# A change to a kernel

A Trainium2 kernel in raw Bass. Each change is traced through the code before it is run; then its result is given, and at the end why.

## The inputs

From the reference program:

~~~python
D_MODEL = 1024
BATCH = 1
SEQ = 512
DEPTH = 2
DEC_BATCH = 8
DEC_SEQ = 16
PAST_LEN = 128
CHUNK = 64
QBLOCK = 128
PLE_DIM = 256
H_RET = 8
DK_RET = D_MODEL // H_RET
DV_RET = 2 * DK_RET
RET_QK = H_RET * DK_RET
RET_V = H_RET * DV_RET
RET_IN = 2 * RET_QK + 2 * RET_V
H_SB = 16
HD_SB = D_MODEL // H_SB
D_FF = 2816
N_RET_LAYERS = (DEPTH + 1) // 2
N_SB_LAYERS = DEPTH // 2
ROPE_BASE = 10000.0
EPS = 1e-6
GN_EPS = 1e-5
kernel_name = 'retnet_stickbreaking_macaron_stream_step'
F32 = jnp.float32
_drawn_inputs = setup_inputs
def setup_inputs(seed: int = 0) -> dict:
    key = jax.random.key(seed)
    ks = jax.random.split(key, 24)
    def nrm(k, shape, scale):
        return jax.random.normal(k, shape, F32) * scale
    def gain(k, shape):
        return 1.0 + 0.02 * jax.random.normal(k, shape, F32)
    return {
        'x_prompt': nrm(ks[0], (BATCH, SEQ, D_MODEL), 1.0),
        'x_sample': nrm(ks[1], (DEC_BATCH, DEC_SEQ, D_MODEL), 1.0),
        'p_prompt': nrm(ks[2], (DEPTH, BATCH, SEQ, PLE_DIM), 1.0),
        'p_sample': nrm(ks[3], (DEPTH, DEC_BATCH, DEC_SEQ, PLE_DIM), 1.0),
        'state_ret': nrm(ks[4], (N_RET_LAYERS, DEC_BATCH, H_RET, DK_RET, DV_RET), 0.5),
        'cache_sb_k': nrm(ks[5], (N_SB_LAYERS, DEC_BATCH, PAST_LEN, H_SB, HD_SB), 1.0),
        'cache_sb_v': nrm(ks[6], (N_SB_LAYERS, DEC_BATCH, PAST_LEN, H_SB, HD_SB), 1.0),
        'norm_ffn_a': gain(ks[7], (DEPTH, D_MODEL)),
        'w_ffn_a_gu': nrm(ks[8], (DEPTH, D_MODEL, 2 * D_FF), D_MODEL ** -0.5),
        'w_ffn_a_down': nrm(ks[9], (DEPTH, D_FF, D_MODEL), D_FF ** -0.5),
        'norm_mix': gain(ks[10], (DEPTH, D_MODEL)),
        'ret_w_in': nrm(ks[11], (N_RET_LAYERS, D_MODEL, RET_IN), D_MODEL ** -0.5),
        'ret_w_out': nrm(ks[12], (N_RET_LAYERS, RET_V, D_MODEL), RET_V ** -0.5),
        'sb_w_qkv': nrm(ks[13], (N_SB_LAYERS, D_MODEL, 3 * H_SB * HD_SB), D_MODEL ** -0.5),
        'sb_w_out': nrm(ks[14], (N_SB_LAYERS, H_SB * HD_SB, D_MODEL), (H_SB * HD_SB) ** -0.5),
        'norm_ffn_b': gain(ks[15], (DEPTH, D_MODEL)),
        'w_ffn_b_gu': nrm(ks[16], (DEPTH, D_MODEL, 2 * D_FF), D_MODEL ** -0.5),
        'w_ffn_b_down': nrm(ks[17], (DEPTH, D_FF, D_MODEL), D_FF ** -0.5),
        'norm_ple': gain(ks[18], (DEPTH, D_MODEL)),
        'ple_w_gate': nrm(ks[19], (DEPTH, D_MODEL, D_MODEL), D_MODEL ** -0.5),
        'ple_w_proj': nrm(ks[20], (DEPTH, PLE_DIM, D_MODEL), PLE_DIM ** -0.5),
        'norm_final': gain(ks[21], (D_MODEL,)),
    }
def setup_inputs(seed=0):
    import zlib
    import numpy as np
    out = dict(_drawn_inputs(seed))
    spreads = {}
    factors = {'norm_ffn_a': 4.548,
     'norm_ffn_b': 6.433,
     'norm_ple': 64.0,
     'norm_final': 7.512,
     'cache_sb_k': 8.0,
     'cache_sb_v': 4.305}
    for name, (base, spread) in spreads.items():
        noise = np.random.default_rng([zlib.crc32(name.encode()), seed]).standard_normal(out[name].shape)
        drawn = base * np.exp(spread * noise) if base else spread * noise
        out[name] = __import__('jax').numpy.asarray(drawn.astype(out[name].dtype))
    for name, factor in factors.items():
        out[name] = (out[name] * factor).astype(out[name].dtype)
    return out
~~~

## The kernel

This version passes the check below. Parts that the changes do not touch are left out, as marked.

~~~python
import concourse.bass as bass
from concourse import mybir
from contextlib import ExitStack
P = 128
D = 1024
KT = D // P
SEQ, STREAMS, STEP = 512, 8, 16
TOK = SEQ + STREAMS * STEP
TT = TOK // P
HALF = TOK // 2
H_RET, DV = 8, 256
H_SB, HD = 16, 64
PAIRS = H_SB * HD // P
D_FF = 2816
PIECES = (8, 8, 6)
assert sum(PIECES) * P == D_FF
FFN_SLOTS = sum(2 * nf + KT for nf in PIECES)
RET_SLOTS, SB_SLOTS, PLE_SLOTS = 64, 32, 10
N_SLOTS = 4 * FFN_SLOTS + RET_SLOTS + SB_SLOTS + 2 * PLE_SLOTS
# ... lines 20 to 27 stand in the diff
                 f"Tv{_h}0", f"SC{_h}", f"g{_h}0", f"Tv{_h}1", f"g{_h}1", f"KV{_h}", f"OS{_h}", f"OP{_h}",
                 f"SS{_h}0", f"SS{_h}1"]
# ... lines 30 to 45 stand in the diff
    def __init__(self, phases):
        self.of = []
        n = fill = unit = fed = g = ple = 0
        for i, ph in enumerate(phases):
            self.of.append(dict(i=i, kind=ph, n=n, fill=fill, unit=unit, fed=fed, g=g, ple=ple, norm=i,
                                ss=3 if ph == "sb" else unit % 4,
                                last=i == len(phases) - 1,
# ... lines 53 to 55 left out
            fills = {"ffn": FFN_SLOTS, "ret": 4 * len(RET_USES), "sb": SB_FILLS, "ple": 16}[ph]
# ... lines 57 to 60 left out
        self.n, self.fill, self.unit, self.fed = n, fill, unit, fed
def trunk(nc, phases, xT, pT, gains, wst, ones_d, ident_d, negtri_d, cs_d, dec_d, rmask_d, smask_d, gpow_d,
          bmask_d, bcap_d, st_d, kc_d, vc_d, y_o, stp_o, sts_o, k_o, v_o):
    F, R = mybir.dt.float32, mybir.dt.float32r
# ... lines 65 to 69 left out
    with ctx:
        def sb(name, shape, dt=F, on=ctx):
            return on.enter_context(nc.sbuf_tensor(name, shape, dt))
# ... lines 73 to 80 left out
        rstd = sb("rstd", [P, TOK])
# ... lines 82 to 92 left out
        y_hi = sb("y_hi", [P, 4, TOK], R)
        y_lo = sb("y_lo", [P, 4, TOK], R)
# ... lines 95 to 115 left out
        with ExitStack() as s:
            negtri = sb("negtri", [P, 2, P], F, s)
            tri = sb("tri", [P, 2, P], R, s)
# ... lines 119 to 124 stand in the diff
            kc = sb("kc", [P, 2, STREAMS, P], F, s)
            vc = sb("vc", [P, 2, STREAMS, P], F, s)
            e = sb("e", [P, 2, ZC], F, s)
            l_hi = sb("l_hi", [P, 2, ZC], R, s)
            l_lo = sb("l_lo", [P, 2, ZC], R, s)
        ps = ctx.enter_context(nc.psum_tensor("ps", [P, 8, 512], F))
        def sem(name):
            return ctx.enter_context(nc.semaphore(name))
        s_raw = [sem(f"s_raw{r}") for r in range(4)]
        s_const, s_x, s_p = sem("s_const"), sem("s_x"), sem("s_p")
        s_ret_in, s_dec, s_s0 = sem("s_ret_in"), sem("s_dec"), sem("s_s0")
        s_sb_in, s_kv = sem("s_sb_in"), [sem("s_kv0"), sem("s_kv1")]
        s_y_out = [sem(f"s_y_out{k}") for k in range(4)]
        s_stp_out, s_sts_out = sem("s_stp_out"), sem("s_sts_out")
# ... lines 139 to 144 stand in the diff
        s_swap, s_stp, s_sts, s_groot, s_yhi = sem("s_swap"), sem("s_stp"), sem("s_sts"), sem("s_groot"), sem("s_yhi")
        s_soft, s_lhi, s_att = sem("s_soft"), sem("s_lhi"), sem("s_att")
        s_free = sem("s_free")
        s_wlo, s_xlo, s_rstd, s_glo, s_plo = sem("s_wlo"), sem("s_xlo"), sem("s_rstd"), sem("s_glo"), sem("s_plo")
        s_sr, s_pm, s_xup, s_out = sem("s_sr"), sem("s_pm"), sem("s_xup"), sem("s_out")
        s_rt, s_rot, s_kvs, s_aggr, s_gn, s_ylo = (sem(n) for n in ("s_rt", "s_rot", "s_kvs", "s_aggr", "s_gn", "s_ylo"))
        s_sp, s_llo, s_cap = sem("s_sp"), sem("s_llo"), sem("s_cap")
        s_apart = sem("s_apart")
        s_ssum, s_rd, s_km, s_qm = sem("s_ssum"), sem("s_rd"), sem("s_km"), sem("s_qm")
        s_stp_kept, s_k_kept, s_v_kept = sem("s_stp_kept"), sem("s_k_kept"), sem("s_v_kept")
        def apart(eng):
            eng.sem_inc(s_apart, 1)
        def halves(ap):
            return ap.rearrange("p (b c) -> p b c", b=2)
        def acc(u):
# ... lines 160 to 169 stand in the diff
        def slot_cols(kind, m):
            if kind == "ffn" and m >= FFN_SLOTS - KT:
                return PIECES[2] * P
            return D
        def next_cols(c, m):
            total = {"ffn": FFN_SLOTS, "ret": RET_SLOTS, "sb": SB_SLOTS, "ple": PLE_SLOTS}[c["kind"]]
# ... lines 176 to 181 stand in the diff
            sp.dma_start(gain[:], gains).then_inc(s_const, 16)
            sp.dma_start(ones[:], ones_d).then_inc(s_const, 16)
            sp.dma_start(ident[:], ident_d).then_inc(s_const, 16)
            for k in range(KT):
                sp.dma_start(x[:, k, :], xT[k]).then_inc(s_x, 16)
            def load(c, m, i=0, per=0, cols=D):
# ... lines 188 to 190 left out
                sp.dma_start(raw[:, r, 0:cols], wst[n, :, 0:cols]).then_inc(s_raw[r], 16)
# ... lines 192 to 207 left out
                sp.wait_ge(s_out, CREDIT + d + 1)
                sp.dma_start(y_o[d], scr[:, d % 4, :]).then_inc(s_y_out[d % 4], 16)
            for s in s_y_out:
# ... lines 211 to 217 stand in the diff
                    for h in range(2):
                        last = nc.tensor.matmul(out[:, h, :], a, b[:, HALF * h:HALF * (h + 1)],
                                                start=start and q == 0, stop=stop and q == 2,
                                                skip_group_check=True)
                return last
            def project(c, m, i, per, u, blocks, src_hi, src_lo, before=None):
                p = (c["n"] + m) % 2
                for b, (wb, xb) in enumerate(blocks):
                    if before is not None:
                        before(b)
                    last = mm3(acc(u), w_hi[:, p, wb * P:(wb + 1) * P], w_lo[:, p, wb * P:(wb + 1) * P],
                               src_hi[:, xb, :], src_lo[:, xb, :], b == 0, b == len(blocks) - 1)
                last.then_inc(s_fill, 1)
            def sum_squares(c):
                u = c["ss"]
                pe.wait_ge(s_ssum, CREDIT + c["fed"] + KT)
                for h in range(2):
                    last = nc.tensor.matmul(acc(u)[:, h, :], ones[:], ssum[:, HALF * h:HALF * (h + 1)],
                                            start=True, stop=True)
                last.then_inc(s_ss, 1)
            def fed(c):
                return lambda b: pe.wait_ge(s_xlo, CREDIT + c["fed"] + b + 1)
            def ffn(c):
# ... lines 241 to 245 left out
                for nf_at, nf in enumerate(PIECES):
                    def body(i, m=m):
                        for j in range(4):
                            first = isinstance(i, int) and i == 0 and nf_at == 0
# ... lines 250 to 290 left out
            def ret(c):
# ... lines 292 to 295 left out
                def body(i):
                    for idx, use in enumerate(uses):
# ... lines 298 to 320 left out
                        if use[:2] == "Tk":
                            pe.wait_ge(s_rot, CREDIT + 2 * h + 2)
                            for t in range(TT):
                                last = nc.tensor.transpose(f[:, t * P:(t + 1) * P], kf[:, t * P:(t + 1) * P], ident[:])
                        elif use[:2] == "Tv":
                            j = int(use[3])
                            pe.wait_ge(s_free, CREDIT + o + uses.index(f"v{hh}{j}") + len(uses) * i + 1)
                            for t in range(TT):
                                last = nc.tensor.transpose(
                                    f[:, t * P:(t + 1) * P], vt_o[:, j * TOK + t * P:j * TOK + (t + 1) * P], ident[:])
                        elif use[:2] == "SC":
                            for t in range(TT):
                                last = nc.tensor.matmul(f[:, t * P:(t + 1) * P], kf[:, t * P:(t + 1) * P],
                                                        qf[:, t * P:(t + 1) * P], start=True, stop=True)
                        elif use[:2] == "KV":
                            pe.wait_ge(s_free, CREDIT + o + uses.index(f"Tv{hh}1") + len(uses) * i + 1)
                            for t in range(4):
                                last = nc.tensor.matmul(f[:, t * DV:(t + 1) * DV], kn[:, t, :], vn[:, t, :],
                                                        start=True, stop=True)
                        elif use[:2] == "OS":
# ... lines 341 to 345 left out
                            last = nc.tensor.matmul(f[:, 0:DV], sc[:, 4, :], vn[:, 4, :], start=False, stop=True)
                        elif use[:2] == "OP":
                            pe.wait_ge(s_kvs, CREDIT + 3 * h + 3)
                            for t in range(4):
                                last = nc.tensor.matmul(f[:, t * DV:(t + 1) * DV], sc[:, t, :], vn[:, t, :],
                                                        start=True, stop=t == 0)
                                if t:
                                    last = nc.tensor.matmul(f[:, t * DV:(t + 1) * DV], qf[:, t * P:(t + 1) * P],
                                                            sp_[:, t - 1, :], start=False, stop=True)
                        elif use[:2] == "SS":
                            pe.wait_ge(s_km, CREDIT + h + 1)
                            half = int(use[3])
                            for s in range(4):
                                last = nc.tensor.matmul(f[:, s * DV:(s + 1) * DV], km[:, 4 * half + s, :], vn[:, 4, :],
                                                        start=True, stop=True)
                        elif use[:2] == "TO":
                            j = int(use[3])
                            pe.wait_ge(s_free, CREDIT + o + uses.index(f"OP{hh}") + len(uses) * i + 1)
                            for t in range(TT):
                                last = nc.tensor.transpose(f[:, t * P:(t + 1) * P],
                                                           vt_o[:, t * DV + j * P:t * DV + (j + 1) * P], ident[:])
                        last.then_inc(s_fill, 1)
                with pe.Fori(0, 3) as i:
                    body(i)
                body(3)
# ... lines 371 to 376 stand in the diff
                        par = r % 2
                        if kind not in "ZR":
                            pe.wait_ge(s_free, CREDIT + frees + units(uses, use) - 2)
                        if kind in "qkvwy":
                            half = "ab".index(use[2])
                            slot, blocks, src = slots(kind, r)
# ... lines 383 to 386 left out
                            cols = slice(HALF * half, HALF * (half + 1))
                            for n, (wb, xb) in enumerate(blocks):
# ... lines 389 to 391 left out
                                for q, (a, b) in enumerate(((wh, hi), (wh, lo), (wl, hi))):
                                    last = nc.tensor.matmul(ps[:, half, 0:HALF], a, b[:, xb, cols],
                                                            start=n == 0 and q == 0,
                                                            stop=n == len(blocks) - 1 and q == 2)
                            last.then_inc(s_fill, 1)
                            continue
                        f = flat(0)
                        if kind == "T":
                            pe.wait_ge(s_free, CREDIT + frees + units(uses, f"v{r}b"))
                            for k in range(TT):
# ... lines 402 to 453 stand in the diff
                    return "qkv".index(kind), whole, "x"
                def body_slots(kind, r):
                    if kind == "w":
                        return 9 + r // 4, [(2 * (r % 4) + k, k) for k in range(2)], "y"
                    return 3 * r + "qkv".index(kind), whole, "x"
                def last_slots(kind, r):
                    if kind in "yw":
                        return 6 + "yw".index(kind), [(r, "yw".index(kind))], "y"
# ... lines 462 to 473 left out
        def _(act):
# ... lines 475 to 477 left out
            def split_hi(c, m, i, per, fill):
                cols = next_cols(c, m)
# ... lines 480 to 568 left out
                    def fill(use):
                        return c["fill"] + uses.index(use) + n_u * i + 1
# ... lines 571 to 614 left out
            def stick(c):
                act.wait_ge(s_sb_in, 48)
                nc.scalar.activation(tri[:], negtri[:], ACT.Copy).then_inc(s_tri, 1)
                root(c)
                nc.scalar.preload_act_table_set("natural_log_exp_and_others")
                def soft(hh, pair, k, filled):
                    if k == 0:
                        act.wait_ge(s_fill, CREDIT + filled)
                        nc.scalar.activation(e[:, hh, :], zf(hh), ACT.Abs).then_inc(s_soft, 1)
                        return
                    act.wait_ge(s_soft, CREDIT + 6 * pair + 2 * (k - 1) + hh + 1)
                    if k == 1:
                        nc.scalar.activation(e[:, hh, :], e[:, hh, :], ACT.Exp, scale=-1.0).then_inc(s_soft, 1)
                    else:
                        nc.scalar.activation(e[:, hh, :], e[:, hh, :], ACT.Ln, bias=1.0).then_inc(s_soft, 1)
                def soft_rest(pair):
                    for k in (1, 2):
# ... lines 632 to 646 stand in the diff
                    split_hi(c, slot, t, 8, fill(f"q{r}b"))
                    lhi(2 * t + a, 0)
                    lhi(2 * t + a, 1)
                    split_hi(c, slot + 1, t, 8, fill(f"k{r}b"))
# ... lines 651 to 659 stand in the diff
                for m, name in enumerate("qkv"):
                    split_hi(c, m, 0, 0, fills + SB_PRE.index(f"{name}0b") + 1)
                soft(0, 0, 0, fills + SB_PRE.index("ZA0") + 1)
                soft(1, 0, 0, fills + SB_PRE.index("ZB0") + 1)
                soft_rest(0)
                fills += len(SB_PRE)
                with act.Fori(0, SB_STEPS) as t:
                    before = fills + len(SB_BODY) * t
                    section(SB_BODY, before, 3, t, 1, 0)
                    section(SB_BODY, before, 6, t, 2, 1)
                    split_hi(c, 9, t, 8, before + SB_BODY.index("w3b") + 1)
                    split_hi(c, 10, t, 8, before + SB_BODY.index("w7b") + 1)
                fills += len(SB_BODY) * SB_STEPS
                t = SB_STEPS
                section(SB_LAST, fills, 3, t, 1, 0)
                lhi(2 * t + 1, 0)
                lhi(2 * t + 1, 1)
# ... lines 677 to 684 stand in the diff
                split_hi(c, 7 + 8 * t, 0, 0, fills + SB_LAST.index("w7b") + 1)
            act.wait_ge(s_const, 48)
            for n in range(2):
                act.wait_ge(s_raw[n], 16)
                nc.scalar.activation(w_hi[:, n, :], raw[:, n, :], ACT.Copy).then_inc(s_whi, 1)
# ... lines 690 to 696 left out
        def _(pool):
            for s in (s_ssum, s_rd, s_km, s_qm, s_stp_kept, s_k_kept, s_v_kept):
                pool.sem_inc(s, CREDIT)
            def add_squares(fed, norm):
                for d in range(KT):
                    pool.wait_ge(s_sq, CREDIT + fed + d + 1)
                    if d == 0:
                        pool.wait_ge(s_ss, CREDIT + norm)
# ... lines 705 to 764 left out
            def stick(c):
                o = c["unit"] + 1
                pool.wait_ge(s_fill, CREDIT + c["fill"])
                pool.dma_start(negtri[:], negtri_d).then_inc(s_sb_in, 16)
                pool.dma_start(bmask[:], bmask_d).then_inc(s_sb_in, 16)
                pool.dma_start(bcap[:], bcap_d).then_inc(s_sb_in, 16)
                def load(pair, par):
                    pool.dma_start(kc[:, par, :, :], kc_d[pair]).then_inc(s_kv[par], 16)
                    pool.dma_start(vc[:, par, :, :], vc_d[pair]).then_inc(s_kv[par], 16)
                def store(pair, par, k_free, v_free):
                    pool.wait_ge(s_free, CREDIT + k_free)
                    apart(pool)
                    pool.dma_start(k_o[pair], bk[:, par, :]).then_inc(s_k_out, 16)
                    pool.wait_ge(s_k_out, 16 * pair + 16)
# ... lines 779 to 781 left out
                    pool.dma_start(v_o[pair], bvt[:]).then_inc(s_v_out, 16)
                    pool.wait_ge(s_v_out, 16 * pair + 16)
# ... lines 784 to 787 left out
                o += units(SB_PRE)
                fills = c["fill"] + len(SB_PRE)
                with pool.Fori(0, SB_STEPS) as t:
                    for r, a in ((1, 0), (2, 1)):
                        store(2 * t + r, r % 2, o + units(SB_BODY, f"k{r}b") + units(SB_BODY) * t,
                              o + units(SB_BODY, f"v{r}b") + units(SB_BODY) * t)
                        pool.wait_ge(s_fill, CREDIT + fills + SB_BODY.index(f"AB{a}") + 1 + len(SB_BODY) * t)
                        apart(pool)
                        load(2 * t + a + 2, a)
                o += units(SB_BODY) * SB_STEPS
                store(PAIRS - 1, 1, o + units(SB_LAST, "k1b"), o + units(SB_LAST, "v1b"))
                pool.wait_ge(s_k_out, 16 * PAIRS)
                pool.wait_ge(s_v_out, 16 * PAIRS)
            add_squares(0, 0)
            for c in plan:
                {"ffn": ffn, "ret": ret, "sb": stick, "ple": lambda c: None}[c["kind"]](c)
                add_squares(c["fed"] + KT, c["norm"] + 1)
        @block.vector
        def _(dve):
# ... lines 807 to 809 left out
            tt, ts, stt = nc.vector.tensor_tensor, nc.vector.tensor_scalar, nc.vector.scalar_tensor_tensor
            def split_lo(c, m, i, per):
                cols = next_cols(c, m)
# ... lines 813 to 818 left out
                tt(w_lo[:, p, 0:cols], raw[:, r, 0:cols], w_hi[:, p, 0:cols].bitcast(F), ALU.subtract).then_inc(s_wlo, 1)
            def feed_lo(c_fed, norm, d):
                dve.wait_ge(s_xhi, CREDIT + c_fed + d + 1)
                stt(out=x_lo[:, d, :], in0=x[:, d, :], scalar=gain[:, norm, d:d + 1],
                    in1=x_hi[:, d, :].bitcast(F), op0=ALU.mult, op1=ALU.subtract).then_inc(s_xlo, 1)
# ... lines 824 to 922 left out
            def ret(c):
# ... lines 924 to 928 left out
                def body(i, last):
                    def u(use):
                        return (o + uses.index(use)) % 4
                    def fill(use):
                        return c["fill"] + uses.index(use) + n_u * i + 1
                    for hh in range(2):
# ... lines 935 to 1021 left out
                        tt(gn[:, 4, :], gn[:, 2, :], gn[:, 3, :], ALU.mult).then_inc(s_gn, 1)
                        dve.wait_ge(s_gn, CREDIT + gk + 7)
                        for t in (4, 0, 1, 2, 3):
                            src = osf[:, 0:DV] if t == 4 else opf[:, t * DV:(t + 1) * DV]
# ... lines 1026 to 1028 left out
                        for half in range(2):
                            use = f"SS{hh}{half}"
                            dve.wait_ge(s_fill, CREDIT + fill(use))
                            s4 = s0[:, 4 * half:4 * half + 4, :].rearrange("p s c -> p (s c)")
                            tt(s4, s4, flat(u(use)), ALU.add).then_inc(s_free, 1)
                    to(1)
                    for d in range(KT):
                        use = f"w{d}"
                        dve.wait_ge(s_fill, CREDIT + fill(use))
                        xd = halves(x[:, d, :])
                        tt(xd, xd, acc(u(use)), ALU.add).then_inc(s_free, 1)
                        if d % 2:
                            split_lo(c, 12 + d // 2, i, 16)
                        if last:
                            feed_lo(c["fed"] + KT, c["norm"] + 1, d)
                with dve.Fori(0, 3) as i:
                    body(i, False)
                body(3, True)
# ... lines 1047 to 1079 stand in the diff
                        tt(bk[:, par, cols], ps[:, h, 0:HALF], rstd[:, cols], ALU.mult).then_inc(s_free, 1)
                    else:
                        if h == 0:
                            dve.wait_ge(s_v_kept, CREDIT + pair)
                        tt(bvt[:, cols], ps[:, h, 0:HALF], rstd[:, cols], ALU.mult).then_inc(s_free, 1)
                def by_token(par, filled):
                    dve.wait_ge(s_fill, CREDIT + filled)
                    nc.vector.tensor_copy(bv[:, par, :, :].rearrange("p t c -> p (t c)"),
                                          flat(0)[:, 0:TOK]).then_inc(s_free, 2)
                def section(uses, fills, slot, t, r, a):
                    def fill(use):
                        return fills + uses.index(use) + 1
                    pr, pa, par = 2 * t + r, 2 * t + a, r % 2
# ... lines 1093 to 1098 left out
                    llo(0, pa)
                    half("k", pr, par, 1, fill(f"k{r}b"))
                    llo(1, pa)
                    split_lo(c, slot + 1, t, 8)
                    half("v", pr, par, 0, fill(f"v{r}a"))
                    half("v", pr, par, 1, fill(f"v{r}b"))
                    split_lo(c, slot + 2, t, 8)
# ... lines 1106 to 1117 stand in the diff
                        half(name, 0, 0, h, fills + SB_PRE.index(f"{name}0{'ab'[h]}") + 1)
                    split_lo(c, m, 0, 0)
                by_token(0, fills + SB_PRE.index("T0") + 1)
                fills += len(SB_PRE)
                with dve.Fori(0, SB_STEPS) as t:
                    before = fills + len(SB_BODY) * t
                    section(SB_BODY, before, 3, t, 1, 0)
# ... lines 1125 to 1133 left out
                for d in range(KT):
                    for h in range(2):
                        add(d, h, fills + SB_LAST.index(f"y{d}{'ab'[h]}") + 1)
                    if d in (3, 5):
                        softplus(d // 4, 2 * t + 1)
                for hh in range(2):
                    llo(hh, 2 * t + 1)
# ... lines 1141 to 1148 stand in the diff
                    feed_lo(c["fed"] + KT, c["norm"] + 1, d)
                split_lo(c, 7 + 8 * t, 0, 0)
            dve.wait_ge(s_const, 48)
            for n in range(2):
                dve.wait_ge(s_whi, CREDIT + n + 1)
                tt(w_lo[:, n, :], raw[:, n, :], w_hi[:, n, :].bitcast(F), ALU.subtract).then_inc(s_wlo, 1)
# ... lines 1155 to 1159 left out
            for d in range(KT):
                if d >= 4:
                    dve.wait_ge(s_y_out[d % 4], 16 * (d // 4))
                stt(out=scr[:, d % 4, :], in0=x[:, d, :], scalar=gain[:, len(plan), d:d + 1], in1=rstd[:],
                    op0=ALU.mult, op1=ALU.mult).then_inc(s_out, 1)
# ... lines 1165 to 1284 left out
~~~

## The check

Each version is built for the chip and then run in the instruction-level simulator with its race detector on. The run must end, and the outputs must be finite and agree with the reference within bounds. A version can fail by a data race, a semaphore race, a deadlock, NaN or inf, wrong values, a read of memory that it has not written, or a refusal by the build. The simulator fills memory that was never written with NaN and refuses most reads of bytes that still belong to an earlier tile.

## Change 1, to the kernel above

~~~diff
--- before.py
+++ after.py
@@ -20,8 +20,10 @@
 CREDIT = 4
 EPS, GN_EPS = 1e-6, 1e-5
 ZC = 1536
-ZB = {0: (0, 0, 512), 1: (512, 128, 384), 3: (896, 384, 128), 2: (1024, 256, 256)}
-Z_PAST, Z_NEW = 1280, 1408
+ZB = {(0, 0): (0, 0), (0, 1): (0, 512), (0, 3): (0, 896), (0, 2): (0, 1024), (1, 2): (0, 1280),
+      (1, 0): (1, 0), (1, 1): (1, 512), (1, 3): (1, 896)}
+ZW = [SEQ - P * _b for _b in range(4)]
+Z_PAST, Z_NEW = 1024, 1280
 RET_USES = []
 for _h in range(2):
     RET_USES += [f"q{_h}"] + (["TO00", "TO01"] if _h else []) + [f"k{_h}", f"v{_h}0", f"Tk{_h}", f"v{_h}1",
@@ -30,16 +32,16 @@
 RET_USES += ["TO10", "TO11"] + [f"w{d}" for d in range(KT)]
 def _sb_half_uses(r, a):
     out = [f"{n}{r}{h}" for n in "qkv" for h in "ab"]
-    return out + [f"RA{a}", f"T{r}", f"RB{a}", f"AA{a}", f"ZA{r}", f"AB{a}", f"ZB{r}"]
+    return out + [f"RA{a}", f"T{r}", f"RB{a}", f"AA{a}", f"AB{a}", f"ZA{r}", f"AS{a}", f"ZB{r}"]
 def _w_uses(n):
     return [f"{n}{d}{h}" for d in range(KT) for h in "ab"]
 SB_PRE = [f"{n}0{h}" for n in "qkv" for h in "ab"] + ["T0", "ZA0", "ZB0"]
 SB_BODY = _sb_half_uses(1, 0) + _sb_half_uses(2, 1) + _w_uses("w")
-SB_LAST = _sb_half_uses(1, 0) + _w_uses("y") + ["RA1", "RB1", "AA1", "AB1"] + _w_uses("w")
+SB_LAST = _sb_half_uses(1, 0) + _w_uses("y") + ["RA1", "RB1", "AA1", "AB1", "AS1"] + _w_uses("w")
 SB_STEPS = H_SB // 4 - 1
 def units(uses, use=None):
     upto = uses if use is None else uses[:uses.index(use) + 1]
-    return sum(0 if u[0] in "ZR" else 2 if u[0] in "TA" else 1 for u in upto)
+    return sum(0 if u[0] in "ZR" else 2 if u[0] == "T" or u[:2] == "AS" else 1 for u in upto)
 SB_FILLS = len(SB_PRE) + SB_STEPS * len(SB_BODY) + len(SB_LAST)
 SB_UNITS = units(SB_PRE) + SB_STEPS * units(SB_BODY) + units(SB_LAST)
 class At:
@@ -119,6 +121,7 @@
             bmask = sb("bmask", [P, 2, P], F, s)
             bcap = sb("bcap", [P, 2, P], F, s)
             bq = sb("bq", [P, 2, TOK], F, s)
+            bqs = sb("bqs", [P, STREAMS, 2, STEP], F, s)
             bk = sb("bk", [P, 2, TOK], F, s)
             bvt = sb("bvt", [P, TOK], F, s)
             bv = sb("bv", [P, 2, TT, P], F, s)
@@ -139,6 +142,7 @@
         s_k_out, s_v_out = sem("s_k_out"), sem("s_v_out")
         s_fill = sem("s_fill")
         s_ss = sem("s_ss")
+        s_row = sem("s_row")
         s_whi, s_xhi, s_sq, s_root = sem("s_whi"), sem("s_xhi"), sem("s_sq"), sem("s_root")
         s_silu, s_sig, s_gate, s_tri = sem("s_silu"), sem("s_sig"), sem("s_gate"), sem("s_tri")
         s_ghi, s_phi, s_ohi = sem("s_ghi"), sem("s_phi"), sem("s_ohi")
@@ -160,10 +164,10 @@
             return ps[:, 2 * u:2 * u + 2, 0:HALF]
         def flat(u):
             return ps[:, 2 * u:2 * u + 2, :].rearrange("p b c -> p (b c)")
-        def zf(hh):
-            return ps[:, 2 + 3 * hh:5 + 3 * hh, :].rearrange("p b c -> p (b c)")
-        def z3(hh):
-            return ps[:, 2 + 3 * hh:5 + 3 * hh, :]
+        def zf(piece):
+            return ps[:, 2 + 3 * piece:5 + 3 * piece, :].rearrange("p b c -> p (b c)")
+        def by_stream(cols, s):
+            return cols.rearrange("p (h s q) -> p h s q", h=2, s=STREAMS)[:, :, s, :]
         def landed(c, m, i=0, per=0):
             n = c["n"] + m
             return n % 4, 16 * (n // 4 + 1) + (4 * per) * i
@@ -176,6 +180,11 @@
             if m + 2 < total:
                 return slot_cols(c["kind"], m + 2)
             return None if c["last"] else D
+        def y_parts(what):
+            top, bottom = slice(0, HD), slice(HD, P)
+            return {"A": [(top, 0, slice(0, SEQ), slice(0, SEQ))],
+                    "B": [(bottom, 1, slice(0, SEQ), slice(0, SEQ))],
+                    "S": [(top, 0, slice(0, P), slice(SEQ, TOK)), (bottom, 0, slice(P, 2 * P), slice(SEQ, TOK))]}[what]
         block = ctx.enter_context(nc.Block())
         @block.sync
         def _(sp):
@@ -211,7 +220,7 @@
                 sp.wait_ge(s, 16 * KT // 4)
         @block.tensor
         def _(pe):
-            for s in (s_fill, s_ss):
+            for s in (s_fill, s_ss, s_row):
                 pe.sem_inc(s, CREDIT)
             def mm3(out, wh, wl, xh, xl, start, stop):
                 for q, (a, b) in enumerate(((wh, xh), (wh, xl), (wl, xh))):
@@ -371,6 +380,11 @@
             def stick(c):
                 pe.wait_ge(s_free, CREDIT + c["unit"])
                 sum_squares(c)
+                def logits(z, par, head, b, z0, start):
+                    rows = slice(HD * head, HD * (head + 1))
+                    w, end = (P, TOK) if b == 4 else (ZW[b], SEQ)
+                    return nc.tensor.matmul(z[:, z0:z0 + w], bk[rows, par, b * P:(b + 1) * P],
+                                            bq[rows, par, b * P:end], start=start, stop=False, skip_group_check=True)
                 def run(uses, slots, frees, t):
                     for use in uses:
                         kind, r = use[0], int(use[1] if use[0] in "qkvwyT" else use[2])
@@ -402,52 +416,63 @@
                                 last = nc.tensor.transpose(f[:, k * P:(k + 1) * P], bvt[:, k * P:(k + 1) * P], ident[:])
                             last.then_inc(s_fill, 1)
                             continue
-                        hh = "AB".index(use[1])
-                        rows = slice(HD * hh, HD * (hh + 1))
-                        head = 4 * t + 2 * r + hh
-                        z = zf(hh)
+                        pair = 2 * t + r
+                        piece = int(use[1] != "A")
+                        z = zf(piece)
                         if kind == "Z":
                             pe.wait_ge(s_free, CREDIT + frees + units(uses, f"k{r}b"))
-                            if hh == 0:
+                            if piece == 0:
+                                for n, b in enumerate((2, 0, 1, 3)):
+                                    op = logits(z, par, 0, b, ZB[0, b][1], b != 3)
+                                    if n == 0:
+                                        op.then_inc(s_row, 1)
+                                pe.wait_ge(s_row, CREDIT + 2 * pair + 1)
+                                last = logits(z, par, 1, 2, ZB[1, 2][1], False)
+                            else:
+                                logits(z, par, 0, 4, Z_NEW, True).then_inc(s_row, 1)
+                                for b in (0, 1, 3):
+                                    logits(z, par, 1, b, ZB[1, b][1], b != 3)
+                                pe.wait_ge(s_row, CREDIT + 2 * pair + 2)
+                                logits(z, par, 1, 4, Z_NEW + P, False)
                                 pe.wait_ge(s_kv[par], 32 * (t + r // 2 + 1))
-                            for n, (b, (z0, q0, w)) in enumerate(ZB.items()):
-                                nc.tensor.matmul(z[:, z0:z0 + w], bk[rows, par, b * P:(b + 1) * P],
-                                                 bq[rows, par, q0:q0 + w],
-                                                 start=b != 3, stop=False, skip_group_check=True)
+                                for s in range(STREAMS):
+                                    last = nc.tensor.matmul(by_stream(z[:, Z_PAST:Z_NEW], s), kc[:, par, s, :],
+                                                            bqs[:, s, :, :], start=False, stop=s == STREAMS - 1,
+                                                            skip_group_check=True)
+                        elif kind == "R":
+                            pe.wait_ge(s_llo, CREDIT + 2 * pair + 2)
+                            for src in (l_hi, l_lo):
+                                for (head, b), (at_piece, z0) in ZB.items():
+                                    for b2 in range(b, 4):
+                                        if at_piece == piece:
+                                            from_piece, from_col = ZB[head, b2]
+                                            last = nc.tensor.matmul(
+                                                z[:, z0 + P * (b2 - b):z0 + ZW[b]], tri[:, int(b2 > b), :],
+                                                src[:, from_piece, from_col:from_col + ZW[b2]], start=False,
+                                                stop=False, skip_group_check=True)
+                                if piece == 1:
+                                    nc.tensor.matmul(z[:, Z_PAST:Z_NEW], tri[:, 0, :], src[:, 1, Z_PAST:Z_NEW],
+                                                     start=False, stop=False, skip_group_check=True)
+                                    nc.tensor.matmul(z[:, Z_PAST:Z_NEW], tri[:, 1, :], src[:, 1, Z_NEW:ZC],
+                                                     start=False, stop=False, skip_group_check=True)
+                                    last = nc.tensor.matmul(z[:, Z_NEW:ZC], tri[:, 0, :], src[:, 1, Z_NEW:ZC],
+                                                            start=False, stop=src is l_lo, skip_group_check=True)
+                        elif use[1] == "S":
+                            f = f[:, 0:2 * P]
+                            nc.tensor.matmul(f, bv[:, par, 4, :], e[:, 1, Z_NEW:ZC], start=True, stop=False,
+                                             skip_group_check=True)
                             for s in range(STREAMS):
-                                nc.tensor.matmul(z[:, Z_PAST + s * STEP:Z_PAST + (s + 1) * STEP], kc[rows, par, s, :],
-                                                 bq[rows, par, SEQ + s * STEP:SEQ + (s + 1) * STEP],
-                                                 start=False, stop=False, skip_group_check=True)
-                            last = nc.tensor.matmul(z[:, Z_NEW:ZC], bk[rows, par, SEQ:TOK], bq[rows, par, SEQ:TOK],
-                                                    start=False, stop=True, skip_group_check=True)
-                        elif kind == "R":
-                            pe.wait_ge(s_llo, CREDIT + head + 1)
-                            last = None
-                            for src in (l_hi, l_lo):
-                                for b, (z0, q0, w) in ZB.items():
-                                    for b2 in range(b, 4):
-                                        y0, p0, w2 = ZB[b2]
-                                        nc.tensor.matmul(z[:, z0 + p0 - q0:z0 + w], tri[:, int(b2 > b), :],
-                                                         src[:, hh, y0:y0 + w2], start=False, stop=False,
-                                                         skip_group_check=True)
-                                nc.tensor.matmul(z[:, Z_PAST:Z_NEW], tri[:, 0, :], src[:, hh, Z_PAST:Z_NEW],
-                                                 start=False, stop=False, skip_group_check=True)
-                                nc.tensor.matmul(z[:, Z_PAST:Z_NEW], tri[:, 1, :], src[:, hh, Z_NEW:ZC],
-                                                 start=False, stop=False, skip_group_check=True)
-                                last = nc.tensor.matmul(z[:, Z_NEW:ZC], tri[:, 0, :], src[:, hh, Z_NEW:ZC],
-                                                        start=False, stop=src is l_lo, skip_group_check=True)
+                                last = nc.tensor.matmul(by_stream(f, s), vc[:, par, s, :],
+                                                        by_stream(e[:, 1, Z_PAST:Z_NEW], s),
+                                                        start=False, stop=s == STREAMS - 1, skip_group_check=True)
                         else:
-                            pe.wait_ge(s_att, CREDIT + head + 1)
+                            head = piece
+                            pe.wait_ge(s_att, CREDIT + 2 * pair + head + 1)
                             for b in range(4):
-                                z0, q0, w = ZB[b]
-                                nc.tensor.matmul(f[:, q0:SEQ], bv[:, par, b, :], e[:, hh, z0:z0 + w],
-                                                 start=b == 0, stop=b == 3, skip_group_check=True)
-                            nc.tensor.matmul(f[:, SEQ:TOK], bv[:, par, 4, :], e[:, hh, Z_NEW:ZC],
-                                             start=True, stop=False, skip_group_check=True)
-                            for s in range(STREAMS):
-                                last = nc.tensor.matmul(f[:, SEQ + s * STEP:SEQ + (s + 1) * STEP], vc[:, par, s, :],
-                                                        e[:, hh, Z_PAST + s * STEP:Z_PAST + (s + 1) * STEP],
-                                                        start=False, stop=s == STREAMS - 1, skip_group_check=True)
+                                at_piece, z0 = ZB[head, b]
+                                last = nc.tensor.matmul(ps[:, head, b * P:SEQ], bv[:, par, b, :],
+                                                        e[:, at_piece, z0:z0 + ZW[b]],
+                                                        start=b == 0, stop=b == 3, skip_group_check=True)
                         last.then_inc(s_fill, 1)
                 whole = [(k, k) for k in range(KT)]
                 def first_slots(kind, r):
@@ -632,15 +657,15 @@
                         for hh in range(2):
                             soft(hh, pair, k, 0)
                 def lhi(pair, hh):
-                    act.wait_ge(s_sp, CREDIT + 3 * (2 * pair + hh) + 3)
+                    act.wait_ge(s_sp, CREDIT + 2 * (2 * pair + hh) + 2)
                     nc.scalar.activation(l_hi[:, hh, :], e[:, hh, :], ACT.Copy).then_inc(s_lhi, 1)
                 def att(pair, hh):
-                    act.wait_ge(s_cap, CREDIT + 2 * (2 * pair + hh) + 2)
+                    act.wait_ge(s_cap, CREDIT + 2 * pair + hh + 1)
                     nc.scalar.activation(e[:, hh, :], zf(hh), ACT.Exp).then_inc(s_att, 1)
-                def yhi(hh, a, filled):
+                def yhi(what, a, filled):
                     act.wait_ge(s_fill, CREDIT + filled)
-                    rows = slice(HD * hh, HD * (hh + 1))
-                    nc.scalar.activation(y_hi[rows, a, :], flat(0)[rows, 0:TOK], ACT.Copy).then_inc(s_ohi, 1)
+                    for rows, bank, src, dst in y_parts(what):
+                        nc.scalar.activation(y_hi[rows, a, dst], ps[rows, bank, src], ACT.Copy).then_inc(s_ohi, 1)
                 def section(uses, fills, slot, t, r, a):
                     def fill(use):
                         return fills + uses.index(use) + 1
@@ -651,9 +676,10 @@
                     split_hi(c, slot + 2, t, 8, fill(f"v{r}b"))
                     att(2 * t + a, 0)
                     att(2 * t + a, 1)
-                    yhi(0, a, fill(f"AA{a}"))
+                    yhi("A", a, fill(f"AA{a}"))
+                    yhi("B", a, fill(f"AB{a}"))
                     soft(0, 2 * t + r, 0, fill(f"ZA{r}"))
-                    yhi(1, a, fill(f"AB{a}"))
+                    yhi("S", a, fill(f"AS{a}"))
                     soft(1, 2 * t + r, 0, fill(f"ZB{r}"))
                     soft_rest(2 * t + r)
                 fills = c["fill"]
@@ -677,8 +703,8 @@
                 split_hi(c, 6 + 8 * t, 0, 0, fills + SB_LAST.index("y7b") + 1)
                 att(2 * t + 1, 0)
                 att(2 * t + 1, 1)
-                yhi(0, 1, fills + SB_LAST.index("AA1") + 1)
-                yhi(1, 1, fills + SB_LAST.index("AB1") + 1)
+                for what in "ABS":
+                    yhi(what, 1, fills + SB_LAST.index(f"A{what}1") + 1)
                 frees = c["unit"] + 1 + SB_UNITS - units(SB_LAST)
                 for d in range(KT):
                     feed(c["fed"] + KT, c["norm"] + 1, d, s_free, frees + units(SB_LAST, f"w{d}b"))
@@ -1047,33 +1073,48 @@
             def stick(c):
                 one_over_rms(c, c["norm"])
                 dve.wait_ge(s_sb_in, 48)
-                def softplus(hh, pair):
-                    sk = 3 * (2 * pair + hh)
-                    dve.wait_ge(s_soft, CREDIT + 6 * pair + 4 + hh + 1)
-                    stt(out=e[:, hh, :], in0=zf(hh), scalar=0.0, in1=e[:, hh, :],
+                def masked(t, piece, table, op):
+                    by_bank = t.rearrange("p (b c) -> p b c", b=3)
+                    last_two = t[:, 768:ZC].rearrange("p (b c) -> p b c", b=2)[:, :, P:2 * P]
+                    if piece == 0:
+                        first = by_bank[:, :, 0:P]
+                        tt(first, first, table[:, 0:1, :].to_broadcast([P, 3, P]), op)
+                        return tt(last_two, last_two, table[:, 0:1, :].to_broadcast([P, 2, P]), op)
+                    first, end = by_bank[:, 0:2, 0:P], t[:, Z_NEW + P:ZC]
+                    tt(first, first, table[:, 0:1, :].to_broadcast([P, 2, P]), op)
+                    tt(last_two, last_two, table[:], op)
+                    return tt(end, end, table[:, 1, :], op)
+                def softplus(piece, pair):
+                    dve.wait_ge(s_soft, CREDIT + 6 * pair + 4 + piece + 1)
+                    stt(out=e[:, piece, :], in0=zf(piece), scalar=0.0, in1=e[:, piece, :],
                         op0=ALU.max, op1=ALU.add).then_inc(s_sp, 1)
-                    dve.wait_ge(s_sp, CREDIT + sk + 1)
-                    e3 = e[:, hh, :].rearrange("p (b c) -> p b c", b=3)
-                    tt(e3[:, :, 0:P], e3[:, :, 0:P], bmask[:, 0:1, :].to_broadcast([P, 3, P]), ALU.mult).then_inc(s_sp, 1)
-                    tt(e3[:, 1:3, 384:512], e3[:, 1:3, 384:512], bmask[:], ALU.mult).then_inc(s_sp, 1)
-                def llo(hh, pair):
-                    dve.wait_ge(s_lhi, CREDIT + 2 * pair + hh + 1)
-                    tt(l_lo[:, hh, :], e[:, hh, :], l_hi[:, hh, :].bitcast(F), ALU.subtract).then_inc(s_llo, 1)
-                def cap(hh, filled):
+                    dve.wait_ge(s_sp, CREDIT + 2 * (2 * pair + piece) + 1)
+                    masked(e[:, piece, :], piece, bmask, ALU.mult).then_inc(s_sp, 1)
+                def llo(piece, pair):
+                    dve.wait_ge(s_lhi, CREDIT + 2 * pair + piece + 1)
+                    tt(l_lo[:, piece, :], e[:, piece, :], l_hi[:, piece, :].bitcast(F), ALU.subtract).then_inc(s_llo, 1)
+                def cap(piece, filled):
                     dve.wait_ge(s_fill, CREDIT + filled)
-                    z = z3(hh)
-                    tt(z[:, :, 0:P], z[:, :, 0:P], bcap[:, 0:1, :].to_broadcast([P, 3, P]), ALU.min).then_inc(s_cap, 1)
-                    tt(z[:, 1:3, 384:512], z[:, 1:3, 384:512], bcap[:], ALU.min).then_inc(s_cap, 1)
-                def ylo(hh, pair, a):
-                    rows = slice(HD * hh, HD * (hh + 1))
-                    dve.wait_ge(s_ohi, CREDIT + 2 * pair + hh + 1)
-                    tt(y_lo[rows, a, :], flat(0)[rows, 0:TOK], y_hi[rows, a, :].bitcast(F), ALU.subtract).then_inc(s_free, 2)
+                    masked(zf(piece), piece, bcap, ALU.min).then_inc(s_cap, 1)
+                def ylo(what, pair, a):
+                    for n, (rows, bank, src, dst) in enumerate(y_parts(what)):
+                        dve.wait_ge(s_ohi, CREDIT + 4 * pair + "ABS".index(what) + n + 1)
+                        op = tt(y_lo[rows, a, dst], ps[rows, bank, src], y_hi[rows, a, dst].bitcast(F), ALU.subtract)
+                    op.then_inc(s_free, 2 if what == "S" else 1)
                 def half(name, pair, par, h, filled):
                     cols = slice(HALF * h, HALF * (h + 1))
                     dve.wait_ge(s_fill, CREDIT + filled)
                     if name == "q":
-                        stt(out=bq[:, par, cols], in0=ps[:, h, 0:HALF], scalar=HD ** -0.5, in1=rstd[:, cols],
-                            op0=ALU.mult, op1=ALU.mult).then_inc(s_free, 1)
+                        op = stt(out=bq[:, par, cols], in0=ps[:, h, 0:HALF], scalar=HD ** -0.5, in1=rstd[:, cols],
+                                 op0=ALU.mult, op1=ALU.mult)
+                        for head in range(2 * h):
+                            rows = slice(HD * head, HD * (head + 1))
+                            op = stt(out=bqs[rows, :, head, :],
+                                     in0=ps[rows, 1, SEQ - HALF:HALF].rearrange("p (s q) -> p s q", s=STREAMS),
+                                     scalar=HD ** -0.5,
+                                     in1=rstd[rows, SEQ:TOK].rearrange("p (s q) -> p s q", s=STREAMS),
+                                     op0=ALU.mult, op1=ALU.mult)
+                        op.then_inc(s_free, 1)
                     elif name == "k":
                         if h == 0:
                             dve.wait_ge(s_k_kept, CREDIT + pair - 1)
@@ -1106,12 +1147,14 @@
                     cap(0, fill(f"RA{a}"))
                     by_token(par, fill(f"T{r}"))
                     cap(1, fill(f"RB{a}"))
-                    ylo(0, pa, a)
-                    ylo(1, pa, a)
+                    for what in "ABS":
+                        ylo(what, pa, a)
                 def add(d, h, filled):
                     cols = slice(HALF * h, HALF * (h + 1))
                     dve.wait_ge(s_fill, CREDIT + filled)
                     tt(x[:, d, cols], x[:, d, cols], ps[:, h, 0:HALF], ALU.add).then_inc(s_free, 1)
+                nc.vector.memset(bqs[0:HD, :, 1, :], 0.0)
+                nc.vector.memset(bqs[HD:P, :, 0, :], 0.0)
                 fills = c["fill"]
                 for m, name in enumerate("qkv"):
                     for h in range(2):
@@ -1141,8 +1184,8 @@
                 split_lo(c, 6 + 8 * t, 0, 0)
                 for hh in range(2):
                     cap(hh, fills + SB_LAST.index(f"R{'AB'[hh]}1") + 1)
-                for hh in range(2):
-                    ylo(hh, 2 * t + 1, 1)
+                for what in "ABS":
+                    ylo(what, 2 * t + 1, 1)
                 for d in range(KT):
                     for h in range(2):
                         add(d, h, fills + SB_LAST.index(f"w{d}{'ab'[h]}") + 1)
~~~

### Trace

1. Diff, in order.
 - Layout: `ZB` is keyed (head, block), `ZW` holds widths, `Z_PAST, Z_NEW = 1024, 1280`. Piece 0 is banks 2-4, piece 1 banks 5-7.
 - Use lists: order becomes `RA,T,RB,AA,AB,ZA,AS,ZB`. `units` gives AA and AB 1 each, AS 2.
 - New buffer `bqs` [P,8,2,16] F (1024 B) and new semaphore `s_row`.
 - `zf(piece)`, `by_stream`, `y_parts`; `s_row` gets CREDIT on PE.
 - PE: `logits`, then Z, R and A rewritten, with stream outputs in AS.
 - ACT: `lhi` and `att` counts, `yhi("A"/"B"/"S")` order.
 - DVE: `masked`, `softplus`, `cap`, `ylo`, bqs writes in `half`, two memsets.
 - SB_LAST tails in ACT and DVE. No hunk falls in the Pool section.

2. Layout. Piece 0 holds (0,0) at 0..512, (0,1) at 512..896, (0,3) at 896..1024, (0,2) at 1024..1280 and (1,2) at 1280..1536. Piece 1 holds (1,0) at 0..512, (1,1) at 512..896, (1,3) at 896..1024, past at 1024..1280 and new at 1280..1536. No block crosses a 512-column bank edge.

3. Are the `start` flags right? ZA: block 2 starts bank 4, block 0 bank 2, block 1 bank 3. Block 3 has start False after block 1 cleared bank 3, so it overwrites. (1,2) has start False in bank 4, whose bits at 1280.. are clear, so it overwrites too. ZB: new head 0 starts bank 7, blocks 0 and 1 start banks 5 and 6, and the rest find clear bits. The zero-region rule of the Trainium skill's PSUM page agrees.

4. Do two row tiles meet in one bank? Head 0 uses rows 0-63 and head 1 rows 64-127. They share bank 4 in ZA and bank 7 in ZB. The first writer of each carries `then_inc(s_row, 1)`, and the head 1 writer waits for 2*pair+1 or 2*pair+2. For pair 0 that is CREDIT+1 and CREDIT+2; for pair 7, CREDIT+15 and CREDIT+16. Two increments per pair match. The following `kc` matmuls span all 128 rows, which include head 1's rows, so they are no separate row tile of one tiling mode.

5. `bqs`: who writes it? Memsets zero [0:64, head 1] and [64:128, head 0]; `half("q", ..., h=1)` runs `range(2)` and writes the other two quarters from bank 1 columns 192..320, the 128 stream tokens. For h=0 `range(0)` is empty. Z waits for `k{r}b` in `s_free`, later on DVE than q's write. It has one copy: the next q write waits for the fill of `q{r}b`, which follows the former ZB on PE. Closed.

6. `masked`. Piece 0: first blocks at 0, 512, 1024; `last_two` at 896 and 1280: exactly the five diagonals. Piece 1: 0 and 512; 896 with table 0, 1280 with table 1; end 1408 with table 1. The past columns stay unmasked. All views are disjoint. `s_sp` rises by 2 per piece: the mask waits 2k+1, `lhi` waits 2k+2. `s_cap` rises by 1 per piece and `att` waits 2*pair+hh+1. The counts hold.

7. Bank turnover in banks 0-1. Let X be the units before T. AA waits X+1, and T's single increment of 2 goes from X to X+2, so it needs T freed. AB waits X+2. AS waits X+4, which needs ylo A and B. The next qa waits X+5, reachable only after ylo S adds 2. In SB_LAST, AA1's own `s_free` wait would pass with y7b still unfreed, which sits in bank 1, while AA1 writes bank 0. Closed.

8. `e` and Z banks. AB reads `e[:, 0]` for (1,2), and ZA comes after AB, so the Abs of `soft(0)`, waiting for ZA's fill, follows both readers. AS reads `e[:, 1]`; `soft(1)` waits for ZB's fill, after AS. ZA rewrites banks 2-4 only after AA's `s_att` wait, ZB banks 5-7 after AB's. Closed.

9. `s_ohi` rises 4 per pair (A 1, B 1, S 2). `ylo` waits 4*pair+1, +2, +3, +4 through `"ABS".index(what) + n + 1`. ACT order A, B, soft 0, S, soft 1 follows the PE fills AA, AB, ZA, AS, ZB, so no cycle appears.

10. R reads pieces across: (1,2) with b2=3 takes `l_hi[:, 1, 896:1024]`. The wait `s_llo` >= CREDIT + 2*pair + 2 covers both pieces. Closed.

11. Who rewrites `vc`? The last PE reader used to be AB; now AS reads it: `by_stream(f, s), vc[:, par, s, :]`. The Pool loop is unchanged: `pool.wait_ge(s_fill, CREDIT + fills + SB_BODY.index(f"AB{a}") + 1 + len(SB_BODY) * t)`, then `load(2 * t + a + 2, a)`, which runs `pool.dma_start(vc[:, par, :, :], vc_d[pair])`.
 - Trip t=0, a=0: the indices are q,k,v halves 0..5, RA0 6, T1 7, RB0 8, AA0 9, AB0 10, ZA1 11, AS0 12, ZB1 13. Pool passes at base+11. AS0's completion makes base+13.
 - So the DMA of pair 2 into `vc[:, 0]` may be issued while PE is still in ZA1, before AS0 reads pair 0's values from `vc[:, 0]`.

12. Does another wait close it? `store(2t+1, 1, ...)` before it waits on `s_free` for k1b and v1b and on its own output DMAs, all independent of AS0. AS0 itself waits for ylo A and B through `s_free`, which only delays it further. `s_kv[0]` is waited by PE in ZB, for a later pair, after AS0. The left-out store lines receive only the k and v counts as arguments. `apart(pool)` increments `s_apart`, and orders nothing with PE. Nothing printed orders the DMA write after AS0's reads. a=1 gives the same with AS1 and `vc[:, 1]`, and each of the three trips repeats it. `kc` is safe: its reader is the previous ZB of that pair.

13. Weighing: flags, row tiles, masks, counts and turnover hold. The stale Pool wait on AB leaves the `vc` reload unordered with AS from the first trip, on every schedule. If data did land early, values would also be wrong, but the race detector should meet the unordered pair first. Forecast: a data race on `vc`.

Verdict before the run: it fails with a data race (chance of passing: 4 in 100).

### Result

The version failed with a data race.

~~~text
RaceCondition: Single-core race (core 0)
READ(vc) without proper synchronization with prior op WRITE(vc) that updates s_kv0 to 64, but this READ only waited on s_kv0 >= 32. The prior op is SDMA packets on SWDGE queue 0 (qPoolDynamic) engines 0,1,2,3,4,5,6,7,8,9,10,11,12,13,14,15 (#57 on engine 0).
Prior Instruction I-13842 :  PL DMACopy out=[dt.float32@vc_set:[[2048, 128], [1, 1024]], R64[Pool_bcreg0_lo:Pool_bcreg0_hi]] in=[dt.float32@vc_d_set:R[Pool_tmp_13839][[1024, 128], [1, 1024]], R64[Pool_bcreg0_lo:Pool_bcreg0_hi]] queue=qPoolDynamic mode=Copy oob_is_err=True cce_op=AluOpType.bypass single_packet=False ant_dge_precooked=False  update:S[s_kv0]+=16
Current Instruction I-8206 :  PE Matmult out=[dt.float32@ps_set:[[4096, 128], [128, 2], [1, 16]]] in=[dt.float32@e_set+2560:[[3072, 128], [128, 2], [1, 16]], dt.float32@vc_set:[[2048, 128], [1, 128]]] start_tensor_calc=False stop_tensor_calc=False tile_size=(128, 128) tile_position=(0, 0) 
~~~

## Trying a fix

Step 11 found it. The prior write is the `vc` DMA of `load(2, 0)`: `kc` brings `s_kv0` to 48, `vc` to 64. The read is AS0's stream matmul (`[[128, 2], [1, 16]]` over `e`), which holds only the 32 of pair 0. Pool must wait for `AS{a}`, the new last reader.

~~~diff
--- before.py
+++ after.py
@@ -818,5 +818,5 @@
                         store(2 * t + r, r % 2, o + units(SB_BODY, f"k{r}b") + units(SB_BODY) * t,
                               o + units(SB_BODY, f"v{r}b") + units(SB_BODY) * t)
-                        pool.wait_ge(s_fill, CREDIT + fills + SB_BODY.index(f"AB{a}") + 1 + len(SB_BODY) * t)
+                        pool.wait_ge(s_fill, CREDIT + fills + SB_BODY.index(f"AS{a}") + 1 + len(SB_BODY) * t)
                         apart(pool)
                         load(2 * t + a + 2, a)
~~~

AS0 is index 12, so Pool now passes at base+13, once the last `vc[:, 0]` read has completed; AS1 guards `vc[:, 1]` alike. No cycle appears: the reloaded `kc[:, 0]` is first needed in ZB2 and `kc[:, 1]` in the next trip's ZB1, both after the matching AS on PE. No count or space changes. The remaining risk is a second fault in later trips, the tail or the values, which the first stop hid. Chance of passing: 88 in 100.

The patched version passed the check.

The pass confirms that waiting for `AS{a}` closes the race for both slots and that no other fault stops the simulated run; the patched version was not run on a chip. It cures the fault and keeps the whole change. It gives up the overlap of both reloads with `ZA` and `AS`, for `kc` too, whose reader is an earlier ZB. The forecast's "the next trip's ZB1" is, after the third trip, `ZB1` of `SB_LAST`.

## Why change 1 failed

A reload may be issued only after the last read by a compute engine, here PE, of the bytes that it overwrites, so the loader's wait must not pass before that read is done; here the fill count of `AS{a}` serves. Before the change the last reader of `vc` was `AB{a}`, so the same Pool line protected it. A chip could be harmed too: nothing printed holds the DMA back, and the Trainium skill's architecture overview calls unsynced concurrent access a real hazard. No run on a chip shows wrong values.

The trace in hindsight. Steps 11 and 12 decided it, and both hold. Step 7 rests on the base passed as `frees`, whose call lines are left out, and step 12 partly on the left-out lines of `store`. The simulator pass of the patched version, which differs from the failing one only in this wait, supports the closed doubts on bank turnover, `s_row`, `bqs` and the semaphore counts in simulation; it settles nothing about them on a chip.

To carry over. When a change moves the last read of a reloaded buffer to a later step, find the wait in the loader that frees the buffer, here in Pool code the diff did not touch, and check that it cannot pass before the new last read is done.
